# A change to a kernel

A Trainium2 kernel in raw Bass. Each change is traced through the code before it is run; then its result is given, and at the end why.

## The inputs

From the reference program:

~~~python
D_MODEL = 2048
BATCH = 1
SEQ = 512
DEPTH = 1
DEC_BATCH = 1
DEC_SEQ = 32
PAST_LEN = 256
CHUNK = 64
N_META = 16
MIX_WIDTH = D_MODEL
HEAD_DIM = 128
ATTN_WIDTH = MIX_WIDTH // 2
CONV_WIDTH = MIX_WIDTH - ATTN_WIDTH
N_HEADS = ATTN_WIDTH // HEAD_DIM
CONV_GROUP = 128
CONV_K = 3
D_FF = ((8 * D_MODEL // 3 + 255) // 256) * 256
IN_WIDTH = 3 * ATTN_WIDTH + 3 * CONV_WIDTH
SPLITS = [ATTN_WIDTH, 2 * ATTN_WIDTH, 3 * ATTN_WIDTH, 3 * ATTN_WIDTH + CONV_WIDTH, 3 * ATTN_WIDTH + 2 * CONV_WIDTH]
Q_BLOCK = 128
EPS = 1e-6
SB_SCALE = HEAD_DIM ** -0.5
kernel_name = "hymba_stickbreak_shortconv_stream_step"
_drawn_inputs = setup_inputs
def setup_inputs(seed: int = 0) -> dict:
    key = jax.random.key(seed)
    ks = jax.random.split(key, 20)
    f32 = jnp.float32
    def nrm(k, shape, scale):
        return jax.random.normal(k, shape, f32) * scale
    def gain(k, shape):
        return 1.0 + 0.05 * jax.random.normal(k, shape, f32)
    return {
        "x_prompt": nrm(ks[0], (BATCH, SEQ, D_MODEL), 1.0),
        "x_sample": nrm(ks[1], (DEC_BATCH, DEC_SEQ, D_MODEL), 1.0),
        "cache_k": nrm(ks[2], (DEPTH, DEC_BATCH, PAST_LEN, N_HEADS, HEAD_DIM), 1.0),
        "cache_v": nrm(ks[3], (DEPTH, DEC_BATCH, PAST_LEN, N_HEADS, HEAD_DIM), 1.0),
        "state_conv": nrm(ks[4], (DEPTH, DEC_BATCH, CONV_K - 1, CONV_WIDTH), 1.0),
        "meta": nrm(ks[5], (N_META, D_MODEL), 1.0),
        "w_in": nrm(ks[6], (DEPTH, D_MODEL, IN_WIDTH), D_MODEL ** -0.5),
        "w_out": nrm(ks[7], (DEPTH, MIX_WIDTH, D_MODEL), MIX_WIDTH ** -0.5),
        "conv_w": nrm(ks[8], (DEPTH, CONV_K, CONV_WIDTH), CONV_K ** -0.5),
        "g_pre_mix": gain(ks[9], (DEPTH, D_MODEL)),
        "g_post_mix": gain(ks[10], (DEPTH, D_MODEL)),
        "g_attn_out": gain(ks[11], (DEPTH, ATTN_WIDTH)),
        "g_conv_out": gain(ks[12], (DEPTH, CONV_WIDTH)),
        "g_pre_ffn": gain(ks[13], (DEPTH, D_MODEL)),
        "g_post_ffn": gain(ks[14], (DEPTH, D_MODEL)),
        "w_gate": nrm(ks[15], (DEPTH, D_MODEL, D_FF), D_MODEL ** -0.5),
        "w_up": nrm(ks[16], (DEPTH, D_MODEL, D_FF), D_MODEL ** -0.5),
        "w_down": nrm(ks[17], (DEPTH, D_FF, D_MODEL), D_FF ** -0.5),
    }
def setup_inputs(seed=0):
    import zlib
    import numpy as np
    out = dict(_drawn_inputs(seed))
    spreads = {}
    factors = {}
    for name, (base, spread) in spreads.items():
        noise = np.random.default_rng([zlib.crc32(name.encode()), seed]).standard_normal(out[name].shape)
        drawn = base * np.exp(spread * noise) if base else spread * noise
        out[name] = __import__('jax').numpy.asarray(drawn.astype(out[name].dtype))
    for name, factor in factors.items():
        out[name] = (out[name] * factor).astype(out[name].dtype)
    return out
~~~

## The kernel

This version passes the check below. Parts that the changes do not touch are left out, as marked.

~~~python
from contextlib import ExitStack
import concourse.bass as bass
from concourse import mybir
F32 = mybir.dt.float32
F32R = mybir.dt.float32r
ALU = mybir.AluOpType
ACT = mybir.ActivationFunctionType
P = 128
EPS = 1e-6
def build_layer(nc, x_prompt, x_sample, cache_k, cache_v, state_conv, meta, w_in, w_out, conv_w,
                g_pre_mix, g_post_mix, g_attn_out, g_conv_out, g_pre_ffn, g_post_ffn,
                w_gate, w_up, w_down,
# ... lines 13 to 30 left out
    QB = MAIN // P
# ... lines 32 to 72 left out
    with ExitStack() as ctx:
# ... lines 74 to 77 left out
        def sem(name):
            return ctx.enter_context(nc.semaphore(name))
# ... lines 80 to 96 left out
        neg1_r = sb_at("neg1", 211648, [P, P], F32R)
        neg1 = neg1_r[:, :].bitcast(F32)
# ... lines 99 to 132 left out
        m1, u2, m7 = ([sb_at(f"{name}_{odd}", (at, at_odd)[odd], [P, TH]) for odd in range(2)]
# ... lines 134 to 169 left out
        ps = ctx.enter_context(nc.psum_tensor("ps", [P, 8, 512], F32))
        acc = [ps[:, 2 * s:2 * s + 2, 0:HALF] for s in range(2)]
        acc_late = [ps[:, 2 * s:2 * s + 2, 0:LHALF] for s in range(2)]
        def x_bank(c, j):
            n = P if j < QB else TAIL + TS
            return ps[:, 2 + 2 * (c % 3) + j // 3, (j % 3) * P:(j % 3) * P + n]
        bank_a, bank_b, bank_c, bank_d = (ps[:, 4 + j, :] for j in range(4))
        score_banks = [bank_a, bank_b, bank_c]
        x_loaded = [[sem(f"x_loaded{j}_{h}") for h in range(3)] for j in range(QB + 1)]
        cols_loaded = sem("cols_loaded")
        const_ready = sem("const_ready")
        pool_step = sem("pool_step")
# ... lines 182 to 310 left out
        def turned_bank(u, is_y):
            return ps[:, 1 + turn_no(u, is_y) % 7, :]
# ... lines 313 to 399 left out
        def step_bank(step, letter):
            return ps[:, 4 * (step % 2) + "acb".index(letter), 0:TH]
        def quarter(buf, t, n):
            return buf[:, ((1, 2), (0, 3))[t][n], :]
        def down_banks(d, q):
            pair = {"a": 3 * (d % 2), "c": 1, "b": 2}["acababa"[q]]
            return ps[:, 2 * pair:2 * pair + 2, 0:TH]
# ... lines 407 to 409 left out
        def _(sp):
# ... lines 411 to 463 left out
            for p in range(HEADS // 2, (HEADS + GROUPS) // 2):
                load_pair(p, CONV_COLS)
            def load_out(q):
                at_col = q % (KC // 2) * 2 * P
                for k in range(4):
                    load((4, q, T_OUT), k, w_out_v[:, TK * (k % 2):TK * (k % 2 + 1),
                                                   at_col + k // 2 * P:at_col + (k // 2 + 1) * P])
            for q in range(2):
                load_out(q)
            sp.wait_ge(mixed, HEADS + GROUPS)
            sp.wait_ge(conv_stored, 32)
            sp.wait_ge(k_stored, 48 * HEADS)
            for j in range(2):
                sp.wait_ge(v_stored[j], 48 * HEADS // 2)
            for j in range(RING):
                sp.wait_ge(h_stored[j], 16 * (KC // RING))
            for q in range(2, KC):
                load_out(q)
                if q < 6:
                    c0 = 4 * (q - 2)
                    sp.dma_start(resid[:, c0:c0 + 4, :], h_scr[:, c0:c0 + 4, :]).then_inc(h_loaded, 16)
            for k in range(PRE):
                load((4, KC, T_OUT), k, gate_up[k // 2][:, TK * (k % 2):TK * (k % 2 + 1), 0:P])
            def load_panel(step, half):
                _, loaded, _ = panel_of(step, half)
                if step < STEPS:
                    src = gate_up[step % 2][:, KH * half:KH * (half + 1), step // 2 * 2 * P:(step // 2 + 1) * 2 * P]
                else:
                    b, m = (step - STEPS) // NQ, (step - STEPS) % NQ
                    src = w_down_v[:, half, first_pair[b]:first_pair[b + 1], 4 * P * m:4 * P * (m + 1)]
                sp.dma_start(panel_view(step, half), src).then_inc(loaded, 16)
            sp.wait_ge(lo_ready, T_FF)
            load_panel(0, 0)
            load_panel(0, 1)
            def store_hidden(j):
                sp.wait_ge(hid_split, j + 1)
                for part, src in enumerate((hid_hi, hid_lo)):
                    sp.dma_start(ff_scr[part][:, :, j, :], src[:, :, :].bitcast(F32)).then_inc(hid_stored, 16)
            for step in range(1, ALL):
                if step == 1:
                    sp.wait_ge(tile_lo, ring(0, T1) + 1)
                elif step > 2:
                    sp.wait_ge(tile_lo, ring(step - 2, B22) + 1)
                load_panel(step, 0)
                if step == 1:
                    sp.wait_ge(xs_lo, 6)
                    sp.wait_ge(s_made, 4)
                else:
                    sp.wait_ge(tile_lo, ring(step - 1, T1) + 1)
                load_panel(step, 1)
                if step == LAST + 3:
                    store_hidden(FF // 2 - 1)
                if step > 3 and step % 2 == 0 and step // 2 - 2 < FF // 2 - 1:
                    store_hidden(step // 2 - 2)
                if step == ALL - NQ + 1:
                    sp.wait_ge(product_done, 7 * (ALL - NQ))
                    sp.dma_start(h2_back[:, :, :], h_scr[:, :, LATE]).then_inc(h2_back_loaded, 16)
            for u in range(UNITS):
                g, j = u // (QB + 1), u % (QB + 1)
                n, f = rows_of(j), slice(4 * P * g, 4 * P * (g + 1))
                sp.wait_ge(y_made, u + 1)
                out = y_prompt[0][j * P:(j + 1) * P, f] if j < QB else y_sample[0][:, f]
                sp.dma_start(out, y_tok[0:n, j, f]).then_inc(y_stored, 16)
            sp.wait_ge(y_stored, 16 * UNITS)
        @block.tensor
        def _(pe):
            acts = (act_hi, act_lo)
            halves_of_tile = (list(range(TK // 2)), list(range(TK // 2, TK)))
            def chunk(phase, k, no, points, late=False):
                if not known(no) or no >= 2:
                    pe.wait_ge(chunk_copied, no - 1)
                out = (acc_late if late or phase[0] != PAIR_T else acc)[(k // 2) % 2]
                for half in range(2):
                    pe.wait_ge(lo_ready, tile_no(phase, k + half) + 1)
                    for part in range(2):
                        mm = multiply((k + half) % SLOTS, TK, P, 0, *acts, TK * half, out,
                                      halves_of_tile[part], half == 0, half == 1)
                        if part == 0:
                            points[2 * half]()
                    mm.then_inc((first_used, chunk_done)[half], 1)
# ... lines 544 to 550 stand in the diff
                        pe.wait_ge(h_left, c - 2)
                        pe.wait_ge(h_right, c - 2)
                    if c == 2:
                        pe.wait_ge(cols_ready, 1)
                    for j in range(QB + 1):
                        if c in x_parts:
# ... lines 557 to 563 stand in the diff
                if c >= 3:
                    k = c - 3
                    if k % TK == 0:
                        pe.wait_ge(lo_ready, k // TK + 1)
                    pe.wait_ge(x_ready, k + 1)
                    mm = multiply(k // TK, TK, P, 0, act_hi, act_lo, k // TK * TK, acc[0], [k % TK],
                                  k < TK, k >= TK)
                    if k % TK == TK - 1:
                        mm.then_inc((first_used, chunk_done)[k // TK], 1)
            pe.wait_ge(h_left, KC)
            pe.wait_ge(h_right, KC)
            def input_sums():
                pe.wait_ge(diag_ready, 1)
                for j in range(QB + 1):
                    n = P if j < QB else TAIL + TS
                    mm = nc.tensor.matmul((bank_a, bank_b)[j // 4][:, j % 4 * P:j % 4 * P + n], neg1[0:n, :],
                                          buf_e[0:n, j * P:j * P + n], start=j % 4 == 0, stop=True,
                                          skip_group_check=True)
                mm.then_inc(ms_ready, 1)
            def row_sums(added_up, made, total, square):
                pe.wait_ge(added_up, KC - 1)
                for part, x in enumerate((total, square)):
                    if part:
                        pe.wait_ge(made, KC)
                    for h, bank in enumerate((bank_a, bank_b)):
                        mm = nc.tensor.matmul(bank[:, 0:LHALF], neg1[:, :], x[:, h * LHALF:(h + 1) * LHALF],
                                              start=part == 0, stop=part == 1)
                mm.then_inc(ms_ready, 1)
            def into(out, w, x, start=False):
                return nc.tensor.matmul(out, w, x, start=start, stop=True, skip_group_check=True)
            def scores(a):
                pe.wait_ge(chunk_copied, 3 * a + 3)
                pe.wait_ge(kc_copied, a + 1)
                if known(a) and a == 0:
                    pe.wait_ge(bank_b_clear, 1)
                else:
                    pe.wait_ge(o_copied, a)
                into(bank_a, kT[:, 0:P], qT[:, NMETA:TP], start=True)
                into(bank_b[:, 0:queries_of[1]], kT[:, P:2 * P], qT[:, P:TP], start=True)
                into(bank_c[:, 0:B3 - B2], kT[:, 2 * P:3 * P], qT[:, 2 * P:TP], start=True)
                into(bank_c[:, B3 - B2:ZW - B2], kT[:, 3 * P:4 * P], qT[:, 3 * P:TP])
                for j in range(2):
                    at_b = BC - B1 + j * TS
                    into(bank_b[:, at_b:at_b + TS], kcT[:, j * P:(j + 1) * P], qT[:, TP:T])
                into(bank_b[0:TAIL, BTT - B1:BANK], kT[:, MAIN:TP], qT[:, MAIN:TP])
                into(bank_b[0:TS, BNN - B1:BTT - B1], kT[:, TP:T], qT[:, TP:T]).then_inc(z_ready, 1)
            def exponents(a):
                pe.wait_ge(sp_split, a + 1)
                def wide_sum(out, w, at_z, n):
                    into(out, w, sp_hi[:, at_z:at_z + n])
                    into(out, w, sp_lo[:, at_z:at_z + n])
                wide_sum(bank_a, tri_r, 0, BANK)
                wide_sum(bank_b[:, 0:BNN - B1], tri_r, B1, BNN - B1)
                wide_sum(bank_c[:, 0:ZW - B2], tri_r, B2, ZW - B2)
                into(bank_b[0:TAIL, BTT - B1:BANK], tri[0:TAIL, 0:TAIL], relu[0:TAIL, BTT:B2])
                into(bank_b[0:TS, BNN - B1:BTT - B1], tri[0:TS, 0:TS], relu[0:TS, BNN:BTT])
                def last_queries(i, n):
                    end = key_block_at[i] % BANK + queries_of[i]
                    return score_banks[key_block_at[i] // BANK][:, end - n:end]
                for j in range(1, QB):
                    n = queries_of[j]
                    for i in range(j):
                        if n >= 256:
                            wide_sum(last_queries(i, n), neg1_r[:, :], key_block_at[j], n)
                        else:
                            into(last_queries(i, n), neg1, relu[:, key_block_at[j]:key_block_at[j] + n])
                for i in range(QB):
                    into(last_queries(i, TAIL), neg1[0:TAIL, :], relu[0:TAIL, BTT:B2])
                into(bank_b[:, BC - B1:BC - B1 + TS], neg1, relu[:, BC + TS:BC + 2 * TS])
                new = relu[0:TS, BNN:BTT]
                into(bank_b[:, BC - B1:BNN - B1].rearrange("p (b n) -> p b n", b=2), neg1[0:TS, :],
                     new.unsqueeze(1).broadcast_to([TS, 2, TS])).then_inc(e_ready, 1)
            def attend(a, par, bank_free):
                pe.wait_ge(w_ready, a + 1)
                pe.wait_ge(ends_copied, a + 1)
                pe.wait_ge(vc_loaded, 16 * (a + 1))
                pe.wait_ge(*bank_free)
                v = vtok[:, par]
                for j in range(QB):
                    n = queries_of[j]
# ... lines 644 to 649 left out
            def norm_main(n, *bank_free):
                pe.wait_ge(sq_split, n + 1)
                pe.wait_ge(*bank_free)
                into(bank_d, neg1_r[:, :], sq_hi, start=True)
                into(bank_d, neg1_r[:, :], sq_lo).then_inc(n1_ready, 1)
            def norm_ends(n, bank=None):
# ... lines 656 to 658 left out
                into(bank[:, 256:256 + TS], neg1, buf_e[:, TP:T], start=True)\
# ... lines 660 to 744 left out
            def out_part(e, half, ks):
# ... lines 746 to 748 left out
                for k in ks:
                    c = TK * half + k
                    for w, part in ((hi, 0), (hi, 1), (lo, 0)):
                        x = mx_lo[t][:, (c + 1) % KC, :] if part else mx_hi[t][:, c, :]
                        mm = nc.tensor.matmul(ps[:, n % 4, 0:TH], w[:, k, :], x,
                                              start=c == 0 and w is hi and part == 0,
                                              stop=c == KC - 1 and w is lo, skip_group_check=True)
                if ks[-1] == TK - 1:
                    mm.then_inc((first_used, chunk_done)[half], 1)
            def out_sums(t):
                for part, (x, added_up) in enumerate(((buf_g[:, tokens_of(t)], (sq_added, (KC - 1) * (t + 1))),
# ... lines 760 to 762 left out
                    mm = nc.tensor.matmul(ps[:, 4 + 2 * t, 0:TH], neg1[:, :], x, start=part == 0, stop=part == 1)
# ... lines 764 to 777 left out
            for e in range(2, 2 * KC):
# ... lines 779 to 787 left out
                if e == KC + 9:
                    pe.wait_ge(h2_summed, 4)
                    nc.tensor.matmul(ps[:, 5, 0:TH], neg1[:, :], h2_sq[0][:, 0, :], start=True, stop=True)\
                        .then_inc(ms_ready, 1)
            out_sums(1)
            def pre_product(k):
# ... lines 794 to 798 left out
                for c in range(KH):
                    for w, part in ((hi, 0), (hi, 1), (lo, 0)):
                        mm = nc.tensor.matmul(step_bank(step, "ac"[q]), w[:, c, :], xs[q][:, part, c, :],
                                              start=c == 0 and w is hi and part == 0, stop=c == KH - 1 and w is lo,
                                              skip_group_check=True)
                mm.then_inc(product_done, 1)
            def h2_sums(g):
                pe.wait_ge(h2_squared, 4 + g + 1)
                for c in range(4 * g, 4 * g + 4):
                    mm = nc.tensor.matmul(ps[:, 7, 0:TH], neg1[:, :], h2_sq[1][:, c, :], start=c == 0, stop=c == KC - 1)
                if g == 3:
                    mm.then_inc(ms_ready, 1)
            def keep_busy(n):
                for _ in range(n):
                    nc.tensor.matmul(ps[:, 3, 0:TH], neg1_r[:, :], xs[A11][:, 0, 0, :], start=True, stop=True,
                                     skip_group_check=True)
# ... lines 815 to 828 left out
            def product(out, i, x, begins, ends):
                hi, lo = tile_of(t_hi, i), tile_of(t_lo, i)
                for k in range(KH):
                    for w, part in ((hi, 0), (hi, 1), (lo, 0)):
                        mm = nc.tensor.matmul(out, w[:, k, :], xs[x][:, part, k, :],
                                              start=begins and k == 0 and w is hi and part == 0,
                                              stop=k == KH - 1 and w is lo, skip_group_check=True)
# ... lines 836 to 861 left out
            for d in range(DSTEPS):
                b, m = d // NQ, d % NQ
                for q in range(7):
# ... lines 865 to 885 left out
                    for n in range(2):
                        for k in range(KBS[b]):
                            for w, part in ((hi, 0), (hi, 1), (lo, 0)):
                                mm = nc.tensor.matmul(out[:, n, :], w[:, k, n * P:(n + 1) * P], xd[:, slot, part, k, :],
                                                      start=q in (B11, B21, T3) and k == 0 and w is hi and part == 0,
                                                      stop=k == KBS[b] - 1 and w is lo, skip_group_check=True)
                    mm.then_inc(product_done, 1)
            def token_sums(x, begins=False, ends=False):
                for j in range(QB + 1):
                    n = rows_of(j)
                    mm = nc.tensor.matmul(ps[0:n, 0, j:j + 1], x[:, j * P:j * P + n], neg1[:, 0:1],
                                          start=begins and j == 0, stop=ends, skip_group_check=True)
# ... lines 898 to 931 left out
        def _(act):
# ... lines 933 to 940 left out
                act.dma_start(dst, cache[:, :, bass.ds(i, 1), :].rearrange("p j h d -> p (j h) d"))\
                   .then_inc(done, 16)
            def store_head(prompt, sample, i, src, done):
                act.dma_start(prompt[bass.ds(i, 1), 0:MAIN, :].rearrange("h (j p) d -> p (h j) d", p=P),
                              src[:, 0:QB, :]).then_inc(done, 16)
                act.dma_start(prompt[bass.ds(i, 1), MAIN:TP, :].rearrange("h p d -> p (h d)"),
                              src[0:TAIL, QB, :]).then_inc(done, 16)
                act.dma_start(sample[bass.ds(i, 1), :, :].rearrange("h p d -> p (h d)"),
                              src[0:TS, QB + 1, :]).then_inc(done, 16)
            def make_rstd(r):
                act.wait_ge(ms_ready, r + 1)
                if r:
                    out = rstd[:, tokens_of((r - 1) // 2)]
                    A(out, ps[:, 3 + r, 0:TH], ACT.Ln, scale=-1.0 / D, bias=eps[:, 0:1]).then_inc(ms_log, 1)
                else:
                    out = rstd[:, 0:T]
                    A(out[:, 0:MAIN], bank_a[:, 0:MAIN], ACT.Ln, scale=-1.0 / D, bias=eps[:, 0:1])
                    A(out[:, MAIN:T], bank_b[:, 0:T - MAIN], ACT.Ln, scale=-1.0 / D, bias=eps[:, 0:1])\
                        .then_inc(ms_log, 1)
                act.wait_ge(ms_log, r + 1)
                A(out, out, ACT.Exp, scale=-0.5).then_inc(rstd_ready, 1)
            def load_log_table(r):
                A(sq_sums[:, 1, r:r + 1], eps[:, 0:1], ACT.Ln)
            def norm_log_main(n):
                act.wait_ge(n1_ready, n + 1)
                A(buf_e[:, NMETA:TP], bank_d, ACT.Ln, scale=-1.0 / P, bias=eps[:, 0:1])\
                    .then_inc(n1_log, 1)
            def norm_finish(n, bank=bank_d):
                act.wait_ge(n2_ready, n + 1)
                A(buf_e[:, TP:T], bank[:, 256:256 + TS], ACT.Ln, scale=-1.0 / P, bias=eps[:, 0:1])\
                    .then_inc(n2_log, 1)
                act.wait_ge(n2_log, n + 1)
                A(buf_e[:, LATE], buf_e[:, LATE], ACT.Exp, scale=-0.5).then_inc(norm_ready, 1)
            parts = ((bank_a, 0, 512), (bank_b, 512, 512), (bank_c, B2, ZW - B2))
            def soft_begin(a):
                act.wait_ge(z_ready, a + 1)
                for bank, at_z, n in parts:
                    A(soft[:, at_z:at_z + n], bank[:, 0:n], ACT.Abs)
                for bank, at_z, n in parts:
                    last = A(relu[:, at_z:at_z + n], bank[:, 0:n], ACT.Relu)
                last.then_inc(abs_ready, 1)
            def soft_finish(a):
                act.wait_ge(abs_ready, a + 1)
                A(soft, soft, ACT.Exp, scale=-1.0).then_inc(exp_ready, 1)
                act.wait_ge(exp_ready, a + 1)
                A(soft, soft, ACT.Ln, bias=1.0).then_inc(log_ready, 1)
            def softplus_high(a):
                act.wait_ge(sp_ready, a + 1)
                A(sp_hi, relu, ACT.Copy).then_inc(sp_hi_ready, 1)
            def weights_of(a):
                act.wait_ge(e_ready, a + 1)
                for bank, at_z, n in parts:
                    last = A(soft[:, at_z:at_z + n], bank[:, 0:n], ACT.Exp)
                last.then_inc(w_made, 1)
            def square_mix(src, n, ready):
                act.wait_ge(*ready)
                if not known(n) or n > 0:
                    act.wait_ge(mixed, n)
                A(buf_e[:, LATE], src[:, LATE], ACT.Square).then_inc(sq_ready, 1)
                act.wait_ge(sq_ready, n + 1)
                A(sq_hi, buf_e[:, NMETA:TP], ACT.Copy).then_inc(sq_hi_ready, 1)
            def square_row(src, out, made, added_up, c):
                if not known(c) or c > 1:
                    act.wait_ge(added_up, c - 1)
                if len(src.shape) == 3:
                    out = out.rearrange("p (h t) -> p h t", h=2)
                A(out, src, ACT.Square).then_inc(made, 1)
            for at_col, rows in ((C_STATE, state_conv[0, 0]), (C_CONVW, conv_w[0]),
                                 (C_PREMIX, g_pre_mix), (C_POSTMIX, g_post_mix),
                                 (C_ATTN, g_attn_out), (C_CONV, g_conv_out),
                                 (C_PREFFN, g_pre_ffn), (C_POSTFFN, g_post_ffn)):
                rows = rows.rearrange("a (g p) -> (a g) p", p=P)
                act.dma_start(col_rows[at_col:at_col + rows.shape[0], :], rows).then_inc(cols_loaded, 16)
            def square_x(h, j):
                n = P if j < QB else TAIL + TS
                k = (QB + 1) * h + j
                for part in ((0, 1), (2,))[h]:
                    act.wait_ge(x_loaded[j][part], 32 if j in (0, QB) else 16)
                if k >= 2:
                    act.wait_ge(x_squared, k - 1)
# ... lines 1021 to 1027 stand in the diff
                if c >= RING:
                    act.wait_ge(h_stored[c % RING], 16 * (c // RING))
                    act.wait_ge(x_ready, c - RING + 1)
                A(h_ring[:, c % RING, 3 * P:T], ps[:, 3 + 2 * (c % 3), 0:T - 3 * P], ACT.Copy)\
                    .then_inc(h_right, 1)
            copy_right(0)
            round_weights((PAIR_T, 0, 0), 0)
            for c in range(KC):
                s = c % RING
                if c + 1 < KC:
                    copy_right(c + 1)
                if c == 0:
                    act.wait_ge(cols_ready, 1)
                act.wait_ge(h_left, c + 1)
                act.wait_ge(h_right, c + 1)
                A(act_hi[:, c, :], h_ring[:, s, :], ACT.Copy, scale=cols[:, C_PREMIX + c:C_PREMIX + c + 1])\
                    .then_inc(x_hi_ready, 1)
                if c % 2:
                    square_x(c // 2 // (QB + 1), c // 2 % (QB + 1))
                if c in (6, 12):
                    round_weights((PAIR_T, 0, 0), c // 6)
            for j in range(KC // 2 - QB - 1, QB + 1):
                square_x(1, j)
            def head(p, u, i, has_attention, has_norm):
                a, n = i - 1, i - 2
                for s in range(6):
                    if s == 1 and has_attention:
                        soft_finish(a)
                        if has_norm:
                            norm_finish(n)
                    round_weights((PAIR_T, p, 0), 6 * u + s + LEAD)
                    if s == 0:
                        if has_attention:
                            act.wait_ge(kc_turned, i)
                        else:
                            act.wait_ge(x_squared, 2 * (QB + 1))
                            for j in range(RING):
                                act.wait_ge(h_stored[j], 16 * (KC // RING))
                        load_cache(kc_v, i, kc_tok, kc_loaded)
                        if has_norm:
                            norm_log_main(n)
                        if has_attention:
                            soft_begin(a)
                    if s == 1:
                        if not has_attention:
                            make_rstd(0)
                        if has_attention:
                            softplus_high(a)
                            act.wait_ge(ends_copied, a + 1)
                            store_head(kp, ks, a, ktok, k_stored)
                            store_head(vp, vs, a, vtok[:, (u + 1) % 2], v_stored[(u + 1) % 2])
                    if s == 3 and has_attention:
                        weights_of(a)
                    if s == 4:
                        if has_attention:
                            square_mix(buf_g[:, :], a, (o_copied, a + 1))
                            act.wait_ge(o_ready, i)
                        load_cache(vc_v, i, vc, vc_loaded)
            def group(p, u, i, first_pair=False):
                last = HEADS - 1
                for s in range(6):
                    if s == 1 and first_pair and u == 0:
                        soft_finish(last)
                        norm_finish(last - 1)
                    round_weights((PAIR_T, p, 0), 6 * u + s + LEAD)
                    if first_pair and u == 0:
                        if s == 0:
                            norm_log_main(last - 1)
                            soft_begin(last)
                        if s == 1:
                            softplus_high(last)
                            act.wait_ge(ends_copied, HEADS)
                            store_head(kp, ks, last, ktok, k_stored)
                            store_head(vp, vs, last, vtok[:, last % 2], v_stored[last % 2])
                        if s == 3:
                            weights_of(last)
                        if s == 4:
                            square_mix(buf_g[:, :], last, (o_copied, HEADS))
                        continue
                    if first_pair and s == 0:
# ... lines 1108 to 1164 left out
            for e in range(2 * KC):
# ... lines 1166 to 1177 left out
                A(squares[n % 2][:, t * TH:(t + 1) * TH], ps[:, n % 4, 0:TH], ACT.Square).then_inc(sq_made, 1)
# ... lines 1179 to 1331 left out
            A(rstd_tok, ps[:, 0, 0:QB + 1], ACT.Ln, scale=-1.0 / D, bias=eps[:, 0:1]).then_inc(ms_log, 1)
# ... lines 1333 to 1337 left out
        def _(dve):
# ... lines 1339 to 1408 left out
            V.memset(sq_sums[:, :, :], 0.0).then_inc(const_ready, 1)
            def copy_left(c):
# ... lines 1411 to 1413 left out
                V.tensor_copy(h_ring[:, c % RING, 0:3 * P], ps[:, 2 + 2 * (c % 3), 0:3 * P])\
# ... lines 1415 to 1582 left out
            for e in range(2 * KC):
# ... lines 1584 to 1591 left out
                V.tensor_scalar(wide_c[:, n, tokens_of(t)], ps[:, n % 4, 0:TH], column(n + C_POSTMIX), None, ALU.mult)\
# ... lines 1593 to 1743 left out
                combine(step + 1, T1)
                c22(step)
                combine(step + 1, T2)
                if step:
                    tile_rest(ring(step + 1, B21))
                c21(step)
                combine(step + 1, T3)
                tile_rest(ring(step + 1, T2))
            def take_down(d, q):
                t, n, before = {B11: (0, 0, None), B21: (0, 0, B11), T2: (1, 0, None), T3: (1, 1, None),
                                T1: (1, 1, T3), T4: (1, 0, T2), B22: (0, 1, None)}[q]
                c = 4 * (d % NQ) + 2 * n
                y = y_parts[c // KH][:, c % KH:c % KH + 2, t * TH:(t + 1) * TH]
                dve.wait_ge(product_done, 7 * (STEPS + d) + q + 1)
                if d == KH // 4 and q == B11:
                    dve.wait_ge(hid_stored, 32 * (FF // 2))
                if before is not None:
                    dve.wait_ge(y_added, 7 * d + before + 1)
                elif d >= NQ:
                    dve.wait_ge(y_added, 7 * (d - NQ) + 7)
                if before is None and d < NQ:
                    V.tensor_copy(y, down_banks(d, q)).then_inc(y_added, 1)
                else:
                    V.tensor_tensor(y, down_banks(d, q), y, ALU.add).then_inc(y_added, 1)
            for d in range(DSTEPS):
                step = STEPS + d
                more = step + 1 < ALL
                if d:
                    take_down(d - 1, B22)
                if d == DSTEPS - 1:
                    dve.wait_ge(y_added, 7 * d)
                    V.memset(ps[:, 0, 0:QB + 1], 0.0).then_inc(sums_clear, 1)
                tile_rest(ring(step, T3))
                combine(step, T4)
                if d == 0:
                    times_gate(LAST)
                take_down(d, B11)
                tile_rest(ring(step, T1))
                take_down(d, B21)
                tile_rest(ring(step, T4))
                if d == 1:
                    hidden_rest(FF // 2 - 1)
                take_down(d, T2)
                tile_rest(ring(step, B22))
                if d == 0:
                    times_gate_rest(LAST)
                    hidden_sums(FF // 2 - 1)
                take_down(d, T3)
                if d == 0:
                    more_hidden_sums(FF // 2 - 1)
                if more:
                    tile_rest(ring(step + 1, B11))
                    combine(step + 1, T1)
                take_down(d, T1)
                if more:
                    combine(step + 1, T2)
                    tile_rest(ring(step + 1, B21))
                take_down(d, T4)
                if more:
                    combine(step + 1, T3)
                    tile_rest(ring(step + 1, T2))
            take_down(DSTEPS - 1, B22)
            dve.wait_ge(last_squared, 2)
            V.tensor_tensor(y_sq_last[:, 3, :], y_sq_last[:, 2, :], y_sq_last[:, 3, :], ALU.add).then_inc(last_added, 1)
            dve.wait_ge(rstd_ready, 6)
            for u in range(UNITS):
                g, j = u // (QB + 1), u % (QB + 1)
                n, f = rows_of(j), slice(4 * P * g, 4 * P * (g + 1))
                dve.wait_ge(h_copied, u + 1)
                dve.wait_ge(y_turned, u + 1)
                V.scalar_tensor_tensor(out=y_tok[0:n, j, f], in0=turned_bank(u, 1)[0:n, :], scalar=rstd_tok[0:n, j:j + 1],
                                       in1=y_tok[0:n, j, f], op0=ALU.mult, op1=ALU.add).then_inc(y_made, 1)
        def add_square(pool, total, square, made, added_up, c):
            pool.wait_ge(made, c + 1)
            if c == 0:
                ins = nc.gpsimd.tensor_copy(total, square)
            else:
                pool.wait_ge(added_up, c)
                ins = nc.gpsimd.tensor_tensor(total, total, square, ALU.add)
            ins.then_inc(added_up, 1)
# ... lines 1824 to 1835 stand in the diff
                pool.wait_ge(lo_ready, k)
                rest_of_weights((PAIR_T, 0, 0), k, nc.gpsimd)
            def mask(buf, made, ready, heads):
                pool.wait_ge(x_squared, 2 * (QB + 1))
                pool.wait_ge(made, heads)
                for at_z, n, first in ((0, P, NMETA), (B1, P, 0), (B3, P, 0), (B2, P, 0), (BTT, TAIL, 0),
                                       (BNN, TS, 0)):
                    x = buf[0:n, at_z:at_z + n]
                    last = G.affine_select(out=x, in_=x, compare_op=ALU.is_gt, fill=0.0, base=first,
                                           pattern=[[1, n]], channel_multiplier=-1)
                last.then_inc(ready, 1)
            for heads in range(1, HEADS + 1):
                mask(relu, sp_made, sp_ready, heads)
                mask(soft, w_made, w_ready, heads)
            for c in range(TK):
                pool.wait_ge(mix_hi, c + 1)
                G.tensor_tensor(mx_lo[0][:, c + 1, :], wide_c[:, c, tokens_of(0)], mx_hi[0][:, c, :].bitcast(F32),
                                ALU.subtract).then_inc(mix_split[0], 1)
            for t in range(2):
                for c in range(KC - 1):
                    total, square = buf_g[:, tokens_of(t)], squares[c % 2][:, t * TH:(t + 1) * TH]
                    pool.wait_ge(sq_made, KC * t + c + 1)
                    if c == 0:
                        ins = G.tensor_copy(total, square)
                    else:
                        pool.wait_ge(sq_added, (KC - 1) * t + c)
                        ins = G.tensor_tensor(total, total, square, ALU.add)
                    ins.then_inc(sq_added, 1)
            for c in range(LASTC):
                add_square(pool, y_sq_sum[:, :], y_sq[c % 2][:, :], y_squared, y_sq_added, c)
_INS = ["x_prompt", "x_sample", "cache_k", "cache_v", "state_conv", "meta", "w_in", "w_out", "conv_w",
        "g_pre_mix", "g_post_mix", "g_attn_out", "g_conv_out", "g_pre_ffn", "g_post_ffn",
        "w_gate", "w_up", "w_down"]
def kernel(**inputs):
    import numpy as _np
    import concourse.bacc as _bacc
    from concourse import mybir as _mybir
    from concourse.bass_utils import run_bass_kernel_spmd as _run
    arrays = {f"in_{n}_dram": _np.ascontiguousarray(inputs[n]) for n in _INS}
    nc = _bacc.Bacc("TRN2", target_bir_lowering=False, num_devices=1)
    args = [nc.dram_tensor(n, a.shape, _mybir.dt.from_np(a.dtype), kind="ExternalInput").ap()
            for n, a in arrays.items()]
    _, seq, d = inputs["x_prompt"].shape
    _, ts, _ = inputs["x_sample"].shape
    tp = inputs["meta"].shape[0] + seq
    depth, _, _, heads, hd = inputs["cache_k"].shape
    state = inputs["state_conv"].shape
    outs = [(1, seq, d), (1, ts, d), (depth, 1, tp, heads, hd), (depth, 1, tp, heads, hd), state,
            (depth, 1, ts, heads, hd), (depth, 1, ts, heads, hd), state]
    for i, shape in enumerate(outs):
        args.append(nc.dram_tensor(f"out_{i}_dram", shape, _mybir.dt.float32, kind="ExternalOutput").ap())
    args.append(nc.dram_tensor("h_scratch", (128, d // 128, tp + ts), _mybir.dt.float32, kind="Internal").ap())
    build_layer(nc, *args)
    r = _run(nc, [arrays], core_ids=[0])
    return tuple(r.results[0][f"out_{i}_dram"] for i in range(len(outs)))
~~~

## The check

Each version is built for the chip and then run in the instruction-level simulator with its race detector on. The run must end, and the outputs must be finite and agree with the reference within bounds. A version can fail by a data race, a semaphore race, a deadlock, NaN or inf, wrong values, a read of memory that it has not written, or a refusal by the build. The simulator fills memory that was never written with NaN and refuses most reads of bytes that still belong to an earlier tile.

## Change 1, to the kernel above

~~~diff
--- before.py
+++ after.py
@@ -544,7 +544,13 @@
                     points[2 * half + 1]()
             def turn(out, src, n):
                 return nc.tensor.transpose(out, src, ident[0:n, 0:n])
-            pe.wait_ge(const_ready, 4)
+            def keep_busy_first(n):
+                for _ in range(n):
+                    nc.tensor.matmul(ps[:, 0, 0:P], neg1_r[:, :], neg1_r[:, :], start=True, stop=True,
+                                     skip_group_check=True)
+            pe.wait_ge(pool_step, 1)
+            keep_busy_first(28)
+            pe.wait_ge(const_ready, 3)
             for c in range(KC + 3):
                 if c < KC:
                     if c >= 3:
@@ -557,7 +563,11 @@
                             pe.wait_ge(x_loaded[j][x_parts.index(c)], 32 if j in (0, QB) else 16)
                         n = P if j < QB else TAIL + TS
                         mm = turn(x_bank(c, j), x_tok[j][0:n, c * P:(c + 1) * P], n)
+                        if c == 0 and j < QB:
+                            keep_busy_first(6)
                     mm.then_inc(x_turned, 1)
+                    if c < 3:
+                        keep_busy_first(6)
                 if c == 1:
                     pe.wait_ge(cols_loaded, 16 * 8)
                     turn(bank_d[:, 0:NCOL], col_rows, NCOL).then_inc(cols_turned, 1)
@@ -1021,7 +1031,7 @@
                 A(squares_out[0:n, k % 2, :],
                   x_tok[j][0:n, h * D // 2:(h + 1) * D // 2], ACT.Square,
                   accum_out=sq_sums[0:n, h, j:j + 1]).then_inc(x_squared, 1)
-            act.wait_ge(const_ready, 4)
+            act.wait_ge(const_ready, 3)
             A(rstd[:, 0:1], eps[:, 0:1], ACT.Copy)
             def copy_right(c):
                 act.wait_ge(x_turned, c + 1)
@@ -1824,12 +1834,11 @@
         @block.gpsimd
         def _(pool):
             G = nc.gpsimd
-            G.memset(neg1, -1.0).then_inc(const_ready, 1)
+            G.memset(neg1, -1.0).then_inc(pool_step, 1)
             G.memset(ident[:, :], 0.0).then_inc(pool_step, 1)
-            pool.wait_ge(pool_step, 1)
+            pool.wait_ge(pool_step, 2)
             G.affine_select(out=ident[:, :], in_=ident[:, :], compare_op=ALU.not_equal, fill=1.0, base=0,
                             pattern=[[-1, P]], channel_multiplier=1).then_inc(const_ready, 1)
-            pool.wait_ge(const_ready, 3)
             G.affine_select(out=tri_r[:, :], in_=neg1, compare_op=ALU.is_ge, fill=0.0, base=0,
                             pattern=[[-1, P]], channel_multiplier=1).then_inc(const_ready, 1)
             for k in range(1, LEAD):
~~~

### Trace

**1. Hunks in order.**
- PE, before the input loop: `keep_busy_first(n)` is defined, issuing n matmuls into `ps[:, 0, 0:P]` (bank 0) with `neg1_r` as both operands. The wait on `const_ready` 4 becomes `pe.wait_ge(pool_step, 1)`, 28 matmuls, then `pe.wait_ge(const_ready, 3)`.
- PE, inside the loop: 6 matmuls after each turn with `c == 0 and j < QB`, and 6 more after the `x_turned` increment while `c < 3`.
- ACT: the wait on `const_ready` goes from 4 to 3.
- Pool: the `neg1` memset increments `pool_step` instead of `const_ready`. The wait before the first `affine_select` becomes 2, and the wait `const_ready >= 3` before `tri_r` is removed.

**2. Total of `const_ready`.** The old increments in print are the `neg1` memset, the `ident` select, the `tri_r` select, and `V.memset(sq_sums...)` on DVE. That makes 4, matching the old waits of 4. The old Pool wait of 3 stood before `tri_r`, so exactly three increments came from elsewhere: two from Pool and one from DVE. No hidden increment fits that arithmetic, since otherwise 3 and 4 would be met early. The new increments are `ident`, `tri_r` and `sq_sums`, so 3. Both printed waits ask for 3, which is the full total, so no subset of increments from two engines can meet them. Lines 1339 to 1408 and other left-out parts could hold another wait on `const_ready`. None is printed, and the verdict does not rest on one.

**3. `pool_step` values.** Pool issues memset `neg1` (1), memset `ident` (2), then waits for 2. The PE wait is for 1. Could the `ident` memset supply that first increment while `neg1` is still being written? The Trainium skill's GPSIMD engine reference says a core starts instruction N+1 only when its share of N is finished, and that an instruction completes when all eight cores have finished. All eight cores finishing the `ident` memset implies all eight had finished `neg1`. The first increment therefore belongs to `neg1`. Both increments come from one queue, with no clear and no second incrementing engine, so the value 1 has one meaning.

**4. Does the PE reach an unwritten `neg1`?** `neg1` is `neg1_r[:, :].bitcast(F32)`, so `G.memset(neg1, -1.0)` writes all 128 x 128 words that `neg1_r[:, :]` reads. The increment sits on the memset itself, and the PE waits for it before matmul 1 of 28. Nothing printed writes those bytes later.

**5. Pool reads after write.** The first select reads and writes `ident` in place, so it needs the `ident` memset. The wait of 2 covers it. The `tri_r` select reads `neg1`. Its old guard was `const_ready >= 3`, which has gone. The same engine reference warns that consecutive Pool instructions are no barrier between Q7 cores, so is a wait on `neg1` still present? `pool.wait_ge(pool_step, 2)` comes after both memsets and ahead of both selects on Pool's queue, so `neg1` is complete. The `ident` select and the `tri_r` select share no buffer: one touches `ident`, the other reads `neg1` and writes `tri_r`. The old wait also covered the DVE `sq_sums` memset, but the `tri_r` select neither reads nor writes `sq_sums`.

**6. Consumers of the constants.** `turn` reads `ident[0:n, 0:n]` only after `pe.wait_ge(const_ready, 3)`, which includes the `ident` select. `exponents` reads `tri_r` and `tri` on the PE queue long after the same wait, which includes the `tri_r` select. `input_sums` reads `neg1` after step 4's wait. ACT reads `eps` in `A(rstd[:, 0:1], eps[:, 0:1], ACT.Copy)`. Its writer is not printed, but the new ACT wait requires every increment the old one did, except the direct `neg1` increment. That one is implied through Pool's wait of 2. Nothing is weakened.

**7. Bank 0, first trips.** For c = 0, `x_bank` gives bank 2 for j = 0, 1, 2 and bank 3 for j = 3, 4. c = 1 gives banks 4 and 5. c = 2 gives 6 and 7. c = 3 returns to 2 and 3. The `turn` into `bank_d` at c = 1 is in bank 7. The busy matmuls write bank 0 columns 0 to 127 only, so no copy by DVE (`ps[:, 2 + 2 * (c % 3), ...]`) or ACT (`ps[:, 3 + 2 * (c % 3), ...]`) meets them in a bank. The `start=True` zero region is bank 0 alone, and the transposed data in banks 2 to 7 keeps its contents.

**8. Bank 0 against `acc[0]`.** `acc[0]` is banks 0 and 1, columns 0 to HALF. The first accumulation is at c = 3, k = 0. The last busy group runs at c = 2, ahead of it on the in-order PE queue. Can stale -128-type sums or set bits leak into the accumulator? `multiply` is called with `k < TK` as its begins argument and `[k % TK]` = [0] at k = 0. Its body is left out, but this accumulator had to begin with a start flag: otherwise it would have added onto the state left in PSUM. The PSUM page says `first_mm` clears the bank's bits and overwrites. From c = 3 to the end no busy matmul is issued, so the running sum at a middle trip, c = 10 with k = 7, and at the last, c = 18 with k = 15, is untouched. The first evacuation of `acc[0]` follows `chunk_done`, after k = 15.

**9. Increment placement.** In the j loop `mm` is assigned only by `turn`. The helper returns nothing and does not assign `mm`. At c = 0 busy matmuls follow j = 0 to 3, then j = 4 turns the tail and `mm.then_inc(x_turned, 1)` attaches to that turn. Five turns are complete by then, as PE matmuls complete in program order. The second group comes after the increment, so it delays the next turns but changes no count.

**10. Operand rules.** K is 128 partitions, M 128, N 128, output fp32 of 512 bytes in one bank. `neg1_r` is already a stationary F32R operand in `norm_main`. As moving operand it is the same dtype, and both operands start at partition 0. F32R on both sides matches the late `keep_busy` form. The helper is defined before its first call, and `ps`, `P` and `neg1_r` exist in the outer scope.

**11. Liveness.** Pool's two memsets have no wait in front of them, so `pool_step` reaches 2 unaided. The two selects then run, and DVE's memset does not depend on the new PE matmuls in any printed line. `const_ready` reaches 3, and PE and ACT continue. No cycle appears.

**12. Weighing.** Counts, order and banks all agree. The riskiest new access is the early read of `neg1_r` by the PE, closed by `pe.wait_ge(pool_step, 1)` with the increment on the first Pool memset. Next is the write into bank 0 before the accumulator, closed by PE order and the starting matmul at k = 0. The remaining doubt is an unprinted wait on `const_ready` 4 and the unprinted body of `multiply`. The forecast is a pass.

Verdict before the run: it passes the check (chance of passing: 92 in 100).

### Result

The version passed the check. It also gave the right result on a Trainium2 chip.

## Why change 1 passed

A near version failed with a semaphore race:

~~~text
SemaphoreRace: Pool (I-28079) increments semaphore 116:const_ready from 2 to 3 and is not ordered after PE (I-911)'s wait for it >= 2, which can be met by DVE (I-24208) (incremented it to 2) and also by this update: on hardware the wait may pass after either.
~~~

From that version to this one:

~~~diff
--- before.py
+++ after.py
@@ -549,7 +549,7 @@
                     nc.tensor.matmul(ps[:, 0, 0:P], neg1_r[:, :], neg1_r[:, :], start=True, stop=True,
                                      skip_group_check=True)
-            pe.wait_ge(const_ready, 2)
+            pe.wait_ge(pool_step, 1)
             keep_busy_first(28)
-            pe.wait_ge(const_ready, 4)
+            pe.wait_ge(const_ready, 3)
             for c in range(KC + 3):
                 if c < KC:
@@ -1032,5 +1032,5 @@
                   x_tok[j][0:n, h * D // 2:(h + 1) * D // 2], ACT.Square,
                   accum_out=sq_sums[0:n, h, j:j + 1]).then_inc(x_squared, 1)
-            act.wait_ge(const_ready, 4)
+            act.wait_ge(const_ready, 3)
             A(rstd[:, 0:1], eps[:, 0:1], ACT.Copy)
             def copy_right(c):
@@ -1835,10 +1835,9 @@
         def _(pool):
             G = nc.gpsimd
-            G.memset(neg1, -1.0).then_inc(const_ready, 1)
+            G.memset(neg1, -1.0).then_inc(pool_step, 1)
             G.memset(ident[:, :], 0.0).then_inc(pool_step, 1)
-            pool.wait_ge(pool_step, 1)
+            pool.wait_ge(pool_step, 2)
             G.affine_select(out=ident[:, :], in_=ident[:, :], compare_op=ALU.not_equal, fill=1.0, base=0,
                             pattern=[[-1, P]], channel_multiplier=1).then_inc(const_ready, 1)
-            pool.wait_ge(const_ready, 3)
             G.affine_select(out=tri_r[:, :], in_=neg1, compare_op=ALU.is_ge, fill=0.0, base=0,
                             pattern=[[-1, P]], channel_multiplier=1).then_inc(const_ready, 1)
~~~

The weak place is the early start of the 28 matmuls. They read `neg1_r` before the full set of constants exists, so they need a wait that means only that `neg1` is written. `pe.wait_ge(pool_step, 1)` gives this: both `pool_step` increments come from Pool, and the first sits on `G.memset(neg1, -1.0)`.

The near version waited for `const_ready` 2, while that semaphore was also raised by DVE's `V.memset(sq_sums[:, :, :], 0.0)` and by Pool's memset and selects. The message names DVE as the increment to 2 and Pool's 2 to 3 as one that could equally meet the wait. The Pool instruction is likely the `ident` select. The rule, that among increments of 1 each, as here, an increment which the wait did not count must be ordered after the wait or after the increments that it counted, fits the message.

By the printed code, DVE adds only 1 there, so a value of 2 already implied the `neg1` memset. Stale data in the near version is unlikely, and a chip run of it is not shown.

With `neg1` moved off, `const_ready` has three printed increments and the waits ask for all 3. `pool.wait_ge(pool_step, 2)` keeps both memsets ahead of both selects. The GPSIMD page asks for such a wait where an instruction reads partitions that a different core wrote; here all four instructions cover the same 128 partitions, so the wait is at least as strong as that rule needs. Bank 0 is used only up to c = 2, before `acc[0]` starts at c = 3.

The trace in hindsight. The forecast was right. Step 3 decided it, with steps 2 and 5: one engine owns `pool_step`, the wait of 3 is the full total, and Pool's wait of 2 replaces the removed one.

Step 8 is false in "stale -128-type sums": the product of two -1 values summed over 128 partitions is +128. Its conclusion does not depend on the sign.

Step 8 also rested on the left-out body of `multiply`, inferring the start flag, and on the unprinted evacuation of `acc[0]`. Step 2 argued away increments in left-out lines by arithmetic, and step 6 left the writer of `eps` unseen. The result settles these doubts for this version: no unmet wait for `const_ready` 4, and no sum left over in bank 0.

To carry over. When a consumer is moved ahead of the full set of setup steps, check that its wait is on a semaphore whose reaching that value has one meaning, not a partial count that increments of two engines, ordered neither after the wait nor after each other, can meet. Recount every wait on the semaphore that lost an increment, and find which remaining wait covers each removed one.
